# A change to a kernel

A Trainium2 kernel in Tile. Each change is traced through the code before it is run; then its result is given, and at the end why.

## The inputs

From the reference program:

~~~python
D_MODEL = 1024
BATCH = 1
SEQ = 1024
DEPTH = 1
DEC_BATCH = 8
DEC_SEQ = 16
PAST_LEN = 256
CHUNK = 64
Q_BLOCK = 2 * CHUNK
HEAD_DIM = 64
H_R = 8
H_F = 8
W_R = H_R * HEAD_DIM
W_F = H_F * HEAD_DIM
DECAY_LORA = 64
AAA_LORA = 64
GATE_LORA = 128
R_COLS = 3 * W_R + DECAY_LORA + AAA_LORA + GATE_LORA
F_COLS = 3 * W_F + H_F
G_COLS = 2 * D_MODEL
P_TOT = R_COLS + F_COLS + G_COLS
SPLIT_R = [W_R, 2 * W_R, 3 * W_R, 3 * W_R + DECAY_LORA, 3 * W_R + DECAY_LORA + AAA_LORA]
D_FF = -(-8 * D_MODEL // (3 * 256)) * 256
EPS = 1e-6
GN_EPS = 64e-5
SCALE = HEAD_DIM ** -0.5
kernel_name = "rwkv7_fox_gated_streaming_step"
_drawn_inputs = setup_inputs
def setup_inputs(seed: int = 0) -> dict:
    key = jax.random.key(seed)
    ks = iter(jax.random.split(key, 40))
    nrm = lambda shape, scale: jax.random.normal(next(ks), shape, jnp.float32) * scale
    uni = lambda shape, lo, hi: jax.random.uniform(next(ks), shape, jnp.float32, lo, hi)
    return {
        'x_prompt': nrm((BATCH, SEQ, D_MODEL), 1.0),
        'x_sample': nrm((DEC_BATCH, DEC_SEQ, D_MODEL), 1.0),
        'cache_fox_k': nrm((DEPTH, DEC_BATCH, PAST_LEN, H_F, HEAD_DIM), 1.0),
        'cache_fox_v': nrm((DEPTH, DEC_BATCH, PAST_LEN, H_F, HEAD_DIM), 1.0),
        'cache_fox_logf': jax.nn.log_sigmoid(3.0 + nrm((DEPTH, DEC_BATCH, PAST_LEN, H_F), 1.0)),
        'state_rwkv': nrm((DEPTH, DEC_BATCH, H_R, HEAD_DIM, HEAD_DIM), 0.5),
        'state_shift': nrm((DEPTH, DEC_BATCH, 1, R_COLS), 1.0),
        'norm1_g': 1.0 + nrm((DEPTH, D_MODEL), 0.1),
        'w_in': nrm((DEPTH, D_MODEL, P_TOT), D_MODEL ** -0.5),
        'rwkv_mu': uni((DEPTH, R_COLS), 0.0, 1.0),
        'rwkv_w0': uni((DEPTH, W_R), -6.5, -1.5),
        'rwkv_w2': nrm((DEPTH, DECAY_LORA, W_R), 0.1),
        'rwkv_a0': nrm((DEPTH, W_R), 0.1),
        'rwkv_a2': nrm((DEPTH, AAA_LORA, W_R), 0.5 * AAA_LORA ** -0.5),
        'rwkv_g2': nrm((DEPTH, GATE_LORA, W_R), GATE_LORA ** -0.5),
        'rwkv_k_k': 0.85 + nrm((DEPTH, W_R), 0.05),
        'rwkv_k_a': 1.0 + nrm((DEPTH, W_R), 0.05),
        'rwkv_r_k': nrm((DEPTH, H_R, HEAD_DIM), 0.1),
        'rwkv_lnx_g': 1.0 + nrm((DEPTH, W_R), 0.1),
        'rwkv_lnx_b': nrm((DEPTH, W_R), 0.01),
        'fox_bf': 3.0 + nrm((DEPTH, H_F), 0.5),
        'p_a': nrm((DEPTH, W_R, D_MODEL), W_R ** -0.5),
        'p_b': nrm((DEPTH, W_F, D_MODEL), W_F ** -0.5),
        'w_out': nrm((DEPTH, D_MODEL, D_MODEL), D_MODEL ** -0.5),
        'norm2_g': 1.0 + nrm((DEPTH, D_MODEL), 0.1),
        'w_gate': nrm((DEPTH, D_MODEL, D_FF), D_MODEL ** -0.5),
        'w_up': nrm((DEPTH, D_MODEL, D_FF), D_MODEL ** -0.5),
        'w_down': nrm((DEPTH, D_FF, D_MODEL), D_FF ** -0.5),
        'final_g': 1.0 + nrm((D_MODEL,), 0.1),
    }
def setup_inputs(seed=0):
    import zlib
    import numpy as np
    out = dict(_drawn_inputs(seed))
    spreads = {}
    factors = {'cache_fox_logf': 2.822, 'rwkv_lnx_b': 8.0}
    for name, (base, spread) in spreads.items():
        noise = np.random.default_rng([zlib.crc32(name.encode()), seed]).standard_normal(out[name].shape)
        drawn = base * np.exp(spread * noise) if base else spread * noise
        out[name] = __import__('jax').numpy.asarray(drawn.astype(out[name].dtype))
    for name, factor in factors.items():
        out[name] = (out[name] * factor).astype(out[name].dtype)
    return out
~~~

## The kernel

This version passes the check below. Parts that the changes do not touch are left out, as marked.

~~~python
import math
from contextlib import ExitStack
import concourse.bass as bass
import concourse.tile as tile
from concourse import mybir
from concourse._compat import with_exitstack
F32 = mybir.dt.float32
F32R = mybir.dt.float32r
BF16 = mybir.dt.bfloat16
AF = mybir.ActivationFunctionType
ALU = mybir.AluOpType
AX = mybir.AxisListType
PSUM = bass.MemoryType.PSUM
DRAM = bass.MemoryType.DRAM
P = 128
DM = 1024
NK = DM // P
SEQ = 1024
NB = 8
DT = 16
PAST = 256
NT = SEQ + NB * DT
NTT = NT // P
G = 384
NG = NT // G
# ... lines 26 to 29 left out
DFF = 2816
NF = DFF // P
# ... lines 32 to 37 left out
UT = 192
NUN = NT // UT
# ... lines 40 to 44 left out
NLO = 2
# ... lines 46 to 48 left out
def hybrid_kernel(ctx: ExitStack, tc: tile.TileContext, d, o):
    nc = tc.nc
    V, S, T, GP = nc.vector, nc.scalar, nc.tensor, nc.gpsimd
    mult, add, sub = ALU.mult, ALU.add, ALU.subtract
    def dma(out, in_):
        return nc.sync.dma_start(out, in_)
    def dma2(out, in_):
        nc.scalar.dma_start(out, in_)
    def pool(name, bufs=1, space=None, side=None, stack=ctx):
        kw = {}
        if space is not None:
            kw["space"] = space
        if side is not None:
            kw["side"] = side
        return stack.enter_context(tc.tile_pool(name=name, bufs=bufs, reuse_waits="tile", **kw))
    dram = pool("dram", 1, DRAM)
    u_s = dram.tile([RC, NT], F32, name="u_s")
    q_s = dram.tile([WR, NT], F32, name="q_s")
    k_s = dram.tile([WR, NT], F32, name="k_s")
    v_s = dram.tile([NT, WR], F32, name="v_s")
    g_s = dram.tile([2 * DM, NT], F32, name="g_s")
    oa_s = dram.tile([WR, NT], F32, name="oa_s")
# ... lines 71 to 76 stand in the diff
    ident = const.tile([P, P], F32, name="ident")
    GP.memset(ident, 0.0)
    GP.affine_select(out=ident, in_=ident, compare_op=ALU.not_equal, fill=1.0, base=0,
                     pattern=[[-1, P]], channel_multiplier=1)
    epsb = const.tile([P, 1], F32, name="epsb")
    GP.memset(epsb, EPS)
    def row_gain(pl, src, name):
        t_ = pl.tile([P, DM], F32, name=name, bufs=1)
        dma(t_, src.broadcast_to([P, DM]))
        return t_
    def xrow(i):
        if i < 8:
            return d["x_prompt"][0, i * P:(i + 1) * P, :]
        return d["x_sample"].rearrange("b t m -> (b t) m")
    def rstd_of(xt, junk):
        ss = small.tile([P, 1], F32, tag="ss", name="ss")
        S.activation(junk, xt, AF.Square, accum_out=ss)
        rs = small.tile([P, 1], F32, tag="rs", name="rs")
        S.activation(rs, ss, AF.Sqrt, scale=1.0 / DM, bias=epsb)
# ... lines 96 to 98 left out
    def norm_T(xt, hn, gbt, i, hi, lo, psp, pstag):
        rr = rstd_of(xt, hn)
        V.scalar_tensor_tensor(hn, in0=xt, scalar=rr, in1=gbt, op0=mult, op1=mult)
        turned(hn, i, hi, lo, psp, pstag)
    def turned(hn, i, hi, lo, psp, pstag):
        g, j = i // 3, (i % 3) * P
        for q in range(2):
            ps = psp.tile([P, 4, P], F32, tag=pstag, name="psn")
            for kk in range(4):
                k = 4 * q + kk
                T.transpose(ps[:, kk, :], hn[:, k * P:(k + 1) * P], ident)
            hs = hi[g][:, 4 * q:4 * q + 4, j:j + P]
            S.copy(hs, ps)
            V.tensor_tensor(lo[g][:, 4 * q:4 * q + 4, j:j + P], ps, hs.bitcast(F32), op=sub)
    raw_pool = []
    def load_w(wp, src, K, M, name, c0=0, hi=None, lo=None, eng=V):
        raw = (raw_pool or [wp])[0].tile([P, K, M], F32, tag="wraw", name="raw_" + name, bufs=wp_raw)
        dma(raw, src)
        if hi is None:
            hi = wp.tile([P, K, M], F32R, tag="hi", name="hi_" + name)
            lo = wp.tile([P, K, M], F32R, tag="lo", name="lo_" + name)
        S.copy(hi[:, :, c0:c0 + M], raw)
        eng.tensor_tensor(lo[:, :, c0:c0 + M], raw, hi[:, :, c0:c0 + M].bitcast(F32), op=sub)
        return hi, lo
    def mm3(ps, wh, wl, xh, xl, nk, k0=0, k1=None):
        for k in range(k0, nk if k1 is None else k1):
            T.matmul(ps, wh(k), xh(k), start=(k == 0), stop=False)
            T.matmul(ps, wh(k), xl(k), start=False, stop=False)
            r = T.matmul(ps, wl(k), xh(k), start=False, stop=(k == nk - 1))
        return r
    st1 = ExitStack()
    wp_raw = 1
    par = pool("par", 1, side="left", stack=st1)
    sth = ExitStack()
    hp = pool("hp", 1, side="right", stack=sth)
    wp1 = pool("wp1", 2, side="right", stack=sth)
    h_hi = [hp.tile([P, NK, G], F32R, name=f"hh{g}") for g in range(NG)]
    h_lo = [hp.tile([P, NK, G], F32R, name=f"hl{g}") for g in range(NG)]
    psg = pool("psg", 3, PSUM, side="right", stack=sth)
    stg = pool("stg", 2, side="right", stack=sth)
# ... lines 139 to 144 left out
    def parameters(pl):
        prow = pl.tile([46, P], F32, name="prow", bufs=1)
        r0 = 0
        for nm in ("rwkv_mu", "rwkv_w0", "rwkv_a0", "rwkv_k_k", "rwkv_k_a", "rwkv_lnx_g", "rwkv_lnx_b", "rwkv_r_k"):
            a = d[nm]
            a = a[0].rearrange("h e -> (h e)") if len(a.shape) == 3 else a[0]
            n = a.shape[0] // P
            dma(prow[r0:r0 + n, :], a.rearrange("(n p) -> n p", p=P))
            pcol[nm] = r0
            r0 += n
        sh_in = pl.tile([14 * NB, P], F32, name="sh_in", bufs=1)
        dma(sh_in, d["state_shift"][0, :, 0, :].rearrange("b (c p) -> (b c) p", p=P))
        pps = psg.tile([P, 512], F32, tag="gm", name="pps")
        T.transpose(pps[:, :r0], prow[:r0, :], ident[:r0, :r0])
        V.tensor_copy(prm[:, :r0], pps[:, :r0])
        V.tensor_scalar(omu, prm[:, 0:14], -1.0, 1.0, op0=mult, op1=add)
        V.tensor_scalar(oka, prm[:, pcol["rwkv_k_a"]:pcol["rwkv_k_a"] + 4], -1.0, 1.0, op0=mult, op1=add)
        shps = psg.tile([P, 512], F32, tag="gm", name="shps")
        T.transpose(shps[:, :14 * NB], sh_in, ident[:14 * NB, :14 * NB])
        V.tensor_copy(shT.rearrange("p c b -> p b c"), shps[:, :14 * NB].rearrange("p (b c) -> p b c", b=NB))
    def pc(nm, i):
        return prm[:, pcol[nm] + i:pcol[nm] + i + 1]
    pending = []
    emitted = set()
    def need(*items):
        while any(it not in emitted for it in items):
            D(1)
    def flush():
        while pending:
            pending.pop(0)()
    def w_in_tile(c0, M):
        return load_w(wp1, d["w_in"][0, :, c0:c0 + M].rearrange("(k p) m -> p k m", p=P), NK, M, f"c{c0}", eng=GP)
    ahead = []
    def gemm_fm(c0, M, evac, done=None):
        w = []
        cur = []
        ahead.append(lambda: w or w.extend(w_in_tile(c0, M)))
        def piece(g, q):
            if g == 0 and q == 0:
                ahead.pop(0)()
                if ahead and not first:
                    ahead[0]()
            if q == 0:
                cur[:] = [psg.tile([P, 512], F32, tag="gm", name="gm")]
            ps = cur[0]
            hi, lo = w
            newest[:] = [mm3(ps[:M, :G], lambda k: hi[:, k, :], lambda k: lo[:, k, :],
                             lambda k: h_hi[g][:, k, :], lambda k: h_lo[g][:, k, :], NK, q, q + 1)]
# ... lines 193 to 202 left out
        for _ in range(n):
            if fq:
                fq.pop(0)()
    def rwkv_tile(ct):
        mu, om = prm[:, ct:ct + 1], omu[:, ct:ct + 1]
        prev = []
        def evac(g, ps):
# ... lines 210 to 217 left out
            if g < 2:
                prev.append(par.tile([P, 1], F32, tag="cv", name="cv", bufs=4))
# ... lines 220 to 237 left out
    first = []
# ... lines 239 to 241 left out
    with tc.tile_pool(name="ph0", bufs=3, reuse_waits="tile", side="left") as ph0:
        g1B = None
        for i in range(NTT):
# ... lines 245 to 250 left out
            hn = ph0.tile([P, DM], F32, tag="hn", name="hn")
# ... lines 252 to 272 left out
    for h0 in (0, 64):
# ... lines 274 to 327 left out
    def W(us):
# ... lines 329 to 341 left out
    def unit_load(u_):
# ... lines 343 to 349 left out
        for ct in (12, 13):
            t_ = rp.tile([P, UT], F32, tag=f"lo{ct}", name=f"lo{ct}", bufs=NLO)
# ... lines 352 to 354 left out
    def prologue(u_, us, out):
# ... lines 356 to 359 left out
        kk = tt_()
# ... lines 361 to 364 left out
        for z in range(2):
            pw, pa_ = ms(), ms()
            for y in (2 * z, 2 * z + 1):
                cs = slice((y % 2) * UT, (y % 2 + 1) * UT)
                T.matmul(pw[:, cs], lw[0:64, y * P:(y + 1) * P], LT[0:64, :], start=True, stop=True)
                T.matmul(pa_[:, cs], lw[64:128, y * P:(y + 1) * P], LT[64:128, :], start=True, stop=True)
            for y in (2 * z, 2 * z + 1):
                cs = slice((y % 2) * UT, (y % 2 + 1) * UT)
# ... lines 373 to 375 left out
        for gs in HALF:
# ... lines 377 to 379 left out
        S.activation(kk, kk, AF.Exp, scale=-0.5)
        yield
        V.tensor_tensor(kk, kr, kk, op=mult)
# ... lines 383 to 386 left out
        V.tensor_tensor_scan(dd, rmask, sw, 0.0, op0=mult, op1=add)
# ... lines 388 to 394 left out
        V.tensor_tensor(sw, dd, sw, op=sub)
        e3 = tt_()
        S.activation(e3, dd, AF.Exp, scale=KAPPA)
        e1 = sw
        S.activation(e1, sw, AF.Exp, scale=-KAPPA)
        e2 = dd
        S.activation(e2, dd, AF.Exp, scale=-KAPPA)
# ... lines 402 to 412 left out
        for y in range(4):
            gs = slice(y * UT, (y + 1) * UT)
            V.tensor_scalar(k2[:, gs], a[:, gs], pc("rwkv_k_a", y), oka[:, y:y + 1], op0=mult, op1=add)
        V.tensor_tensor(uk, k2, uk, op=mult)
        k2 = uk
        V.tensor_tensor(a, a, e3, op=mult)
        rk = tt_()
        for y in range(4):
            gs = slice(y * UT, (y + 1) * UT)
# ... lines 422 to 424 left out
        for gs in HALF:
# ... lines 426 to 428 left out
        out.update(kk=kk, a=a, k2=k2, e1=e1, e2=e2, e3=e3, bv=bv, dmn=dmn, sc=sc, scs=scs)
    def epilogue(u_, yT, bv, LG):
        sq = tt_()
        for gs in HALF:
# ... lines 433 to 437 left out
        for gs in HALF:
# ... lines 439 to 441 left out
        S.activation(sq, sq, AF.Exp, scale=-0.5)
        V.tensor_tensor(yT, yT, sq, op=mult)
        for y in range(4):
            gs = slice(y * UT, (y + 1) * UT)
            V.tensor_scalar(yT[:, gs], yT[:, gs], pc("rwkv_lnx_g", y), pc("rwkv_lnx_b", y), op0=mult, op1=add)
        V.tensor_tensor(yT, yT, bv, op=add)
        yield
        for z, gs in enumerate(HALF):
# ... lines 450 to 454 left out
    def rwkv_unit(u_, us, nu, pre, last):
# ... lines 456 to 458 left out
        kk, a, k2, e1, e2, e3, bv, dmn, sc, scs = (
            pre[n] for n in ("kk", "a", "k2", "e1", "e2", "e3", "bv", "dmn", "sc", "scs"))
        nxt_pre, nxt, nus = {}, [], None
        def step(g):
            for x in g:
                next(x, None)
# ... lines 465 to 491 left out
        def masked(dst, src, c0, hs, eng=V):
# ... lines 493 to 517 left out
        for q in range(4):
            qs = slice(32 * q, 32 * q + 32)
            t0 = 32 * (q % 2)
# ... lines 521 to 525 left out
        X = inv_tile()
# ... lines 527 to 529 left out
        for s in range(15):
            n, m = 15 - s, s + 1
            tmp = rp.tile([P, P], F32, tag="tmp", name="tmp", bufs=2)
# ... lines 533 to 564 left out
        ps = ms()
# ... lines 566 to 572 left out
        ps, ps1 = ms(), ms()
# ... lines 574 to 586 left out
        for q, qs in enumerate(QS):
            t0 = 32 * (q % 2)
# ... lines 589 to 592 left out
        ps = ms()
# ... lines 594 to 598 left out
        for h0 in (0, 64):
            hi(S.copy, p1[h0 + 32:h0 + 64, :], ps[h0 + 32:h0 + 64, :NC12 * 32])
        W(1.5)
        ps = ms()
# ... lines 603 to 606 left out
        for h0 in (0, 64):
# ... lines 608 to 748 left out
    def forget_tile():
        x = lfp.tile([P, NTT * 8], F32, name="fx")
        e = lfp.tile([P, NTT * 8], F32, name="fe")
        y = lfp.tile([P, NTT * 8], F32, name="fy")
        def evac(g, ps):
# ... lines 754 to 756 left out
            def later():
                pt = psg.tile([P, 512], F32, tag="gm", name="lfps")
# ... lines 759 to 762 left out
        def finish():
# ... lines 764 to 776 left out
    def qkv_tile(kind, ct):
        c0 = FC0 + {"q": 0, "k": WR, "v": 2 * WR}[kind] + ct * P
        def evac(g, ps):
# ... lines 780 to 788 left out
            def later():
                pt = psg.tile([P, 3, P], F32, tag="gm", name="pt")
                for j in range(3):
                    T.transpose(pt[:, j, :], s_[:, j * P:(j + 1) * P], ident)
                t_ = stg.tile([P, 3, P], F32, tag="tg", name="tg")
# ... lines 794 to 823 left out
        for _ in prologue(0, us, pre):
# ... lines 825 to 830 left out
        for _ in last[0]:
# ... lines 832 to 836 left out
    shr = rp.tile([P, P], F32, tag="tmp", name="shr", bufs=2)[0:126, :]
# ... lines 838 to 844 left out
    stf = ExitStack()
    psf = pool("psf", 1, PSUM, side="left", stack=stf)
    with tc.tile_pool(name="cum", bufs=1, reuse_waits="tile", side="left") as fp:
        lr = fp.tile([8, SEQ], F32, name="lr8")
        for x in range(2):
            ps = psf.tile([P, 512], F32, tag="pt", name="lrp", bufs=2)
# ... lines 851 to 856 left out
        V.tensor_tensor_scan(cc, one, lr, 0.0, op0=mult, op1=add)
# ... lines 858 to 861 left out
        V.tensor_tensor(cl, cc, ch, op=sub)
# ... lines 863 to 883 left out
        kr = fx.tile([P, SEQ], F32, tag="raw", name=f"kr{h}", bufs=4)
# ... lines 885 to 890 left out
        qr = fx.tile([P, SEQ], F32, tag="raw", name=f"qr{h}", bufs=4)
# ... lines 892 to 897 left out
        qx = fx.tile([68, SEQ], F32, tag="raw", name=f"qx{h}", bufs=4)
# ... lines 899 to 901 left out
        kx = fx.tile([68, SEQ], F32, tag="raw", name=f"kx{h}", bufs=4)
# ... lines 903 to 910 left out
    def prompt_scores(i, ka, kb, qa, qb):
# ... lines 912 to 914 left out
        pt_ = fx.tile([P, 512 * nb], F32, tag=f"pp{nb}", name="pp", bufs=5)
        nm = fx.tile([P, nb], F32, tag=f"nm{nb}", name="nm", bufs=3)
        parts = []
        for b in range(nb):
            k0, k1 = b * 512, min(n, (b + 1) * 512)
# ... lines 920 to 935 left out
        for b, (ps, k0, k1, w) in enumerate(parts):
# ... lines 937 to 946 left out
    def prompt_pv(h, g, pts, vv, fill):
        ops = psf.tile([P, 512], F32, tag="o", name="ops", bufs=1)
# ... lines 949 to 951 left out
            ps = psf.tile([P, 512], F32, tag="pt", name="ptp", bufs=2)
# ... lines 953 to 973 left out
    def sample_constants():
# ... lines 975 to 977 left out
        for hf in range(2):
            dma(lfc[:, :, hf, :], d["cache_fox_logf"][0].rearrange("b (x p) h -> p b x h", p=P)[:, :, hf, :])
        for nm, src in (("c", lfc), ("n", lf[:, 8, :])):
            fh = fsc.tile(list(src.shape), F32R, name="lfh" + nm)
            fl = fsc.tile(list(src.shape), F32R, name="lfl" + nm)
            V.tensor_copy(fh, src)
            V.tensor_tensor(fl, src, fh.bitcast(F32), op=sub)
            lfq.append((fh, fl))
        GP.memset(qblk, 0.0)
        for c in range(4):
            for y in range(2):
                hs = slice(64 * y, 64 * y + 64)
                GP.tensor_copy(qblk[hs, c, :, y * DT:(y + 1) * DT], qn[hs, c, :].rearrange("p (b t) -> p b t", t=DT))
        tmp = fsc.tile([P, 512], F32, name="trt")
        GP.memset(tmp, 1.0)
        GP.memset(tmp[:, 384:512], 0.0)
        GP.affine_select(out=tmp[:, 256:384], in_=tmp[:, 256:384], compare_op=ALU.is_gt, fill=0.0, base=0,
                         pattern=[[-1, P]], channel_multiplier=1)
        GP.tensor_copy(trb, tmp)
# ... lines 997 to 1001 left out
        GP.memset(tmp[0:DT, :], 0.0)
        GP.affine_select(out=tmp[0:DT, 0:240], in_=tmp[0:DT, 0:240], compare_op=ALU.is_ge, fill=NEG, base=-112,
                         pattern=[[1, 240]], channel_multiplier=0)
        GP.affine_select(out=tmp[0:DT, 0:240], in_=tmp[0:DT, 0:240], compare_op=ALU.is_ge, fill=NEG, base=112,
                         pattern=[[-1, 240]], channel_multiplier=1)
        GP.tensor_copy(band, tmp[0:DT, 0:240])
        GP.tensor_copy(sel, ident[:DT, :DT].unsqueeze(1).broadcast_to([DT, 8, DT]))
    def branch_a(ct):
        w, cur = [], []
        def piece(g, q):
            cs = slice(ct * P, (ct + 1) * P)
            if g == 0 and q == 0:
                raw = pa.tile([P, 4, P], F32, tag="raw", name="raw_a", bufs=3)
                dma(raw, d["p_a"][0, :, cs].rearrange("(k p) m -> p k m", p=P))
                hi = pa.tile([P, 4, P], F32R, tag="hi", name="hi_a", bufs=3)
                lo = pa.tile([P, 4, P], F32R, tag="lo", name="lo_a", bufs=3)
                S.copy(hi, raw)
                GP.tensor_tensor(lo, raw, hi.bitcast(F32), op=sub)
                w[:] = [hi, lo]
            hi, lo = w
            oh, ol = oa[g]
            gsl = g_s[cs, g * G:(g + 1) * G]
            if q == 0:
                t_ = pa.tile([P, G], F32, tag="gt", name="ga", bufs=4)
                dma(t_, gsl)
                ps = psm.tile([P, 512], F32, tag="p", name="pm", bufs=3 - n_x)
                cur[:] = [t_, ps]
            t_, ps = cur
            newest[:] = [mm3(ps[:, :G], lambda k: hi[:, k, :], lambda k: lo[:, k, :],
# ... lines 1031 to 1033 left out
            V.tensor_tensor(t_, t_, ps[:, :G], op=mult)
            dma2(gsl, t_)
        return [lambda g=g, q=q: piece(g, q) for g in range(NG) for q in range(2)]
# ... lines 1037 to 1041 left out
    sta, stm = ExitStack(), ExitStack()
    nxt = head_load(0)
    for h in range(8):
        hd = nxt
        for g in range(2):
            pts = [prompt_scores(4 * g + j, *hd[:4]) for j in range(4)]
            prompt_pv(h, g, pts, *hd[4:], ())
            if g == 0 and h < 7:
                with tc.issue_after(turns[-2].ins) if h else ExitStack():
                    nxt = head_load(h + 1)
# ... lines 1052 to 1057 left out
        if h == raw_h:
            raw_pool.append(fx)
            wp_raw = 2
        if h == fox_h - 1:
            D(len(fq))
            flush()
            sth.close()
            fsc = pool("fsc", 1, side="right", stack=stm)
            psm = pool("psm", 1, PSUM, side="right", stack=stm)
            psx.append(pool("psx", 1, PSUM, side="right", stack=sta))
# ... lines 1068 to 1077 left out
            pa = pool("pa", 1, side="right", stack=sta)
            for x in range(NG):
                raw = pa.tile([P, 4, G], F32, tag="oraw", name="oraw", bufs=1)
                dma(raw, oa_s.rearrange("(k p) t -> p k t", p=P)[:, :, x * G:(x + 1) * G])
                hi = pa.tile([P, 4, G], F32R, name=f"oah{x}")
                lo = pa.tile([P, 4, G], F32R, name=f"oal{x}")
                S.copy(hi, raw)
                GP.tensor_tensor(lo, raw, hi.bitcast(F32), op=sub)
                oa.append((hi, lo))
            for ct in range(8):
                fq += branch_a(ct)
        if h == fox_h:
            sample_constants()
    D(len(fq))
    stx.close()
    sta.close()
# ... lines 1094 to 1101 stand in the diff
        return act.tile([P, NK, G], F32R, tag="act", name=name)
    def branch_b(g):
        w = G if g < 2 else SEQ - 2 * G
        raw = mo.tile([P, 4, G], F32, tag="oraw", name="oraw", bufs=1)
        GP.dma_start(raw[:, :, 0:w], ob_s.rearrange("(k p) t -> p k t", p=P)[:, :, g * G:g * G + w])
        hi = mo.tile([P, 4, G], F32R, tag="oh", name=f"obh{g}", bufs=2)
        lo = mo.tile([P, 4, G], F32R, tag="ol", name=f"obl{g}", bufs=2)
        S.copy(hi[:, :, 0:w], raw[:, :, 0:w])
        V.tensor_tensor(lo[:, :, 0:w], raw[:, :, 0:w], hi[:, :, 0:w].bitcast(F32), op=sub)
        if g == 2:
            S.copy(hi[:, :, w:], oT)
            V.tensor_tensor(lo[:, :, w:], oT, hi[:, :, w:].bitcast(F32), op=sub)
        m_hi[g], m_lo[g] = act_tile(f"mh{g}"), act_tile(f"ml{g}")
        ob[g] = (hi, lo)
    ob = {}
    m_hi, m_lo = [None] * NG, [None] * NG
    loads = []
    def merge(g):
        w, cur = [], []
        def piece(ct, q):
            if ct == 0 and q == 0:
                branch_b(g)
            if ct % 2 == 0 and q == 0:
                hi = wp2.tile([P, 4, 2 * P], F32R, tag="hi", name="hi_p")
                lo = wp2.tile([P, 4, 2 * P], F32R, tag="lo", name="lo_p")
                raw = wp2.tile([P, 4, 2 * P], F32, tag="wraw", name="raw_p", bufs=wp_raw)
                loads[:] = [dma(raw, d["p_b"][0, :, ct * P:(ct + 2) * P].rearrange("(k p) m -> p k m", p=P))]
                S.copy(hi, raw)
                GP.tensor_tensor(lo, raw, hi.bitcast(F32), op=sub)
                w[:] = [hi, lo]
            hi, lo = w
            cs = slice((ct % 2) * P, (ct % 2 + 1) * P)
            oh, ol = ob[g]
            if q == 0:
                gb = mo.tile([P, G], F32, tag="gt", name="gb", bufs=3)
                dma(gb, g_s[DM + ct * P:DM + (ct + 1) * P, g * G:(g + 1) * G])
                ta = mo.tile([P, G], F32, tag="ta", name="ta", bufs=3)
                dma(ta, g_s[ct * P:(ct + 1) * P, g * G:(g + 1) * G])
                ps = psm.tile([P, 512], F32, tag="p", name="pm", bufs=3 - n_x)
                cur[:] = [gb, ta, ps]
            gb, ta, ps = cur
            mm3(ps[:, :G], lambda k: hi[:, k, cs], lambda k: lo[:, k, cs],
# ... lines 1144 to 1147 left out
            V.tensor_tensor(gb, gb, ta, op=add)
            S.copy(m_hi[g][:, ct, :], gb)
            V.tensor_tensor(m_lo[g][:, ct, :], gb, m_hi[g][:, ct, :].bitcast(F32), op=sub)
        return [lambda ct=ct, q=q: piece(ct, q) for ct in range(8) for q in range(2)]
    def stream(b):
        kc = fs.tile([P, 2, WR], F32, tag="kc", name="kc", bufs=2)
        vc = fs.tile([P, 2, WR], F32, tag="vc", name="vc", bufs=2)
        with tc.issue_after(loads[0].ins) if loads and b > 1 else ExitStack():
            dma(kc, d["cache_fox_k"][0, b].rearrange("(x p) h e -> p x (h e)", p=P))
            dma(vc, d["cache_fox_v"][0, b].rearrange("(x p) h e -> p x (h e)", p=P))
        kcT = fs.tile([P, 4, 256], F32, tag="kcT", name="kcT", bufs=2)
        for c2 in range(2):
            ps = psf.tile([P, 512], F32, tag="pt", name="kps", bufs=2)
            for c in range(2):
                for x in range(2):
                    T.transpose(ps[:, (2 * c + x) * P:(2 * c + x + 1) * P],
                                kc[:, x, (2 * c2 + c) * P:(2 * c2 + c + 1) * P], ident)
            S.copy(kcT[:, 2 * c2:2 * c2 + 2, :], ps.rearrange("p (c t) -> p c t", c=2))
# ... lines 1166 to 1180 left out
        nm = fs.tile([P, 1], F32, tag="nms", name="nms", bufs=2)
        V.tensor_reduce(nm, sp[:, 0:384], axis=AX.X, op=ALU.max, negate=True)
        pr = fs.tile([P, 384], F32, tag="prs", name="prs", bufs=2)
        sm = fs.tile([P, 1], F32, tag="sms", name="sms", bufs=2)
        S.activation(pr, sp[:, 0:384], AF.Exp, bias=nm, accum_out=sm)
        rc = fs.tile([P, 1], F32, tag="rcs", name="rcs", bufs=2)
        V.reciprocal(rc, sm)
        V.tensor_scalar(pr, pr, rc, None, op0=mult)
        pp = psf.tile([P, 512], F32, tag="pt", name="ppt", bufs=2)
        for x in range(3):
            T.transpose(pp[:, x * P:(x + 1) * P], pr[:, x * P:(x + 1) * P], ident)
        pT = fs.tile([P, 3, P], F32, tag="pT", name="pT", bufs=2)
        V.tensor_copy(pT.rearrange("p x t -> p (x t)"), pp[:, 0:384])
        ops = psf.tile([P, 512], F32, tag="o", name="opss", bufs=1)
        for c in range(4):
            for y in range(2):
                h = 2 * c + y
                for x in range(3):
                    vv = vc[:, x, :] if x < 2 else vn
                    T.matmul(ops[64 * y:64 * y + 64, c * DT:(c + 1) * DT], vv[:, h * 64:(h + 1) * 64],
                             pT[:, x, h * DT:(h + 1) * DT], start=(x == 0), stop=(x == 2))
        S.copy(oT[:, :, b * DT:(b + 1) * DT], ops[:, 0:64].rearrange("p (c t) -> p c t", t=DT))
    for g in range(2):
        fq += merge(g)
    for b in range(NB):
        stream(b)
        D(smp_d[b])
    D(len(fq))
    stf.close()
# ... lines 1210 to 1229 stand in the diff
            S.activation(hn[:, 3 * Q:], x1[i][:, 3 * Q:], AF.Square, accum_out=ss)
            rs = small.tile([P, 1], F32, tag="rs", name="rs")
            S.activation(rs, ss, AF.Sqrt, scale=1.0 / DM, bias=part2[:, i:i + 1])
            rr = small.tile([P, 1], F32, tag="rr", name="rr")
            V.reciprocal(rr, rs)
# ... lines 1235 to 1241 stand in the diff
            for s in range(2):
                c0 = q * Q + s * P
                load_w(wp2, d["w_out"][0, :, c0:c0 + P].rearrange("(k p) m -> p k m", p=P), NK, P, "o",
                       c0=s * P, hi=hi, lo=lo)
            for i in range(NTT):
                g, j = i // 3, (i % 3) * P
                xt = wo.tile([P, Q], F32, tag="xq", name="xq", bufs=3)
                dma(xt, xrow(i)[:, q * Q:(q + 1) * Q])
                ps = pso.tile([P, 512], F32, tag="po", name="po", bufs=3)
                for k in range(NK):
                    mh, ml = m_hi[g][:, k, j:j + P], m_lo[g][:, k, j:j + P]
                    T.matmul(ps[:, :Q], mh, hi[:, k, :], start=(k == 0), stop=False)
                    T.matmul(ps[:, :Q], mh, lo[:, k, :], start=False, stop=False)
                    T.matmul(ps[:, :Q], ml, hi[:, k, :], start=False, stop=(k == NK - 1))
                V.tensor_tensor(x1[i][:, q * Q:(q + 1) * Q], ps[:, :Q], xt, op=add)
                if q == 2:
# ... lines 1258 to 1304 stand in the diff
        part, late = [None, None], []
        def finish(i, hf, xs, r):
# ... lines 1307 to 1315 stand in the diff
                GP.tensor_tensor(yo[:, cs], xs, gB[:, cs], op=mult)
            if hf == 0:
                V.tensor_scalar(bb, ss, 1.0 / DM, EPS, op0=mult, op1=add)
                return
            if late:
                with tc.issue_after(r.ins):
                    late.pop(0)()
            def scaled():
                rs = small.tile([P, 1], F32, tag="rs", name="rs")
                S.activation(rs, ss, AF.Sqrt, scale=1.0 / DM, bias=bb)
                rr = small.tile([P, 1], F32, tag="rr", name="rr")
                V.reciprocal(rr, rs)
                if i < 8:
                    V.tensor_scalar(yo, yo, rr, None, op0=mult)
                    dma(o["y_p"][0, i * P:(i + 1) * P, :], yo)
                    return
                ys = o["y_s"].rearrange("b t m -> (b t) m")
                S.activation(yo[:, 0:512], yo[:, 0:512], AF.Copy, scale=rr)
                V.scalar_tensor_tensor(yo[:, 512:], in0=xs, scalar=rr, in1=gB[:, 512:], op0=mult, op1=mult)
                dma2(ys[:, 0:512], yo[:, 0:512])
                dma(ys[:, 512:], yo[:, 512:])
# ... lines 1337 to 1349 stand in the diff
        "w_gate", "w_up", "w_down", "final_g"]
_OUTS = [("y_p", (1, 1024, 1024)), ("y_s", (8, 16, 1024)),
         ("k_p", (1, 1, 1024, 8, 64)), ("v_p", (1, 1, 1024, 8, 64)), ("lf_p", (1, 1, 1024, 8)),
         ("state_p", (1, 1, 8, 64, 64)), ("shift_p", (1, 1, 1, 1792)),
         ("k_s", (1, 8, 16, 8, 64)), ("v_s", (1, 8, 16, 8, 64)), ("lf_s", (1, 8, 16, 8)),
         ("state_s", (1, 8, 8, 64, 64)), ("shift_s", (1, 8, 1, 1792))]
def kernel(**inputs):
    import numpy as _np
    import concourse.bacc as _bacc
    import concourse.tile as _tile
    from concourse.bass_utils import run_bass_kernel_spmd as _run
    nc = _bacc.Bacc("TRN2", target_bir_lowering=False, num_devices=1)
# ... lines 1362 to 1371 left out
    return tuple(r.results[0][f"out_{name}"] for name, _ in _OUTS)
~~~

## The check

Each version is built for the chip and then run in the instruction-level simulator with its race detector on. The run must end, and the outputs must be finite and agree with the reference within bounds. A version can fail by a data race, a semaphore race, a deadlock, NaN or inf, wrong values, a read of memory that it has not written, or a refusal by the build. The simulator fills memory that was never written with NaN and refuses most reads of bytes that still belong to an earlier tile. Tile gives a tile its slot at its first write; tiles of one tag take their slots in the order in which the code first writes them, while other ready work may be reordered; a deadlock over slots is found when the kernel is built.

## Change 1, to the kernel above

~~~diff
--- before.py
+++ after.py
@@ -71,6 +71,9 @@
     ob_s = dram.tile([WR, NT], F32, name="ob_s")
     qa_s = dram.tile([8, 4, SEQ], F32, name="qa_s")
     ka_s = dram.tile([8, 4, SEQ], F32, name="ka_s")
+    x1_s = dram.tile([NT, DM], F32, name="x1_s")
+    h2_s = dram.tile([DM, NT], F32, name="h2_s")
+    a_s = dram.tile([DFF, NT], F32, name="a_s")
     const = pool("const", 1, side="left")
     small = pool("small", 4, side="left")
     lfp = pool("lfp", 1, side="left")
@@ -1094,8 +1097,9 @@
     st1.close()
     raw_pool.clear()
     wp_raw = 3
-    wp2 = pool("wp2", 3, side="left")
-    act = pool("act", 6, side="left")
+    stw = ExitStack()
+    wp2 = pool("wp2", 3, side="left", stack=stw)
+    act = pool("act", 6, side="left", stack=stw)
     fs = pool("fs", 1, side="right", stack=stm)
     mo = pool("mo", 1, side="right", stack=stm)
     def act_tile(name):
@@ -1210,20 +1214,15 @@
     fq += merge(2)
     D(len(fq))
     stm.close()
-    x1p = pool("x1p", 1, side="left")
+    x1p = pool("x1p", 1, side="left", stack=stw)
     x1 = [x1p.tile([P, DM], F32, name=f"x1_{i}") for i in range(NTT)]
     with tc.tile_pool(name="wo", bufs=2, reuse_waits="tile", side="right") as wo, \
             tc.tile_pool(name="pso", bufs=2, reuse_waits="tile", space=PSUM, side="left") as pso:
         Q = 256
         lag2 = 2
         gB = row_gain(wo, d["norm2_g"], "gB")
-        f_hi, f_lo = [None] * NG, [None] * NG
         part2 = wo.tile([P, NTT], F32, name="part2", bufs=1)
         def norm2(i):
-            g = i // 3
-            if i % 3 == 0:
-                f_hi[g] = act.tile([P, NK, G], F32R, tag="act", name=f"fh{g}")
-                f_lo[g] = act.tile([P, NK, G], F32R, tag="act", name=f"fl{g}")
             hn = wo.tile([P, DM], F32, tag="hn", name="hn2", bufs=3)
             GP.tensor_tensor(hn[:, 0:3 * Q], x1[i][:, 0:3 * Q], gB[:, 0:3 * Q], op=mult)
             ss = small.tile([P, 1], F32, tag="ss", name="ss")
@@ -1235,7 +1234,16 @@
             V.tensor_scalar(hn[:, 0:2 * Q], hn[:, 0:2 * Q], rr, None, op0=mult)
             S.activation(hn[:, 2 * Q:3 * Q], hn[:, 2 * Q:3 * Q], AF.Copy, scale=rr)
             V.scalar_tensor_tensor(hn[:, 3 * Q:], in0=x1[i][:, 3 * Q:], scalar=rr, in1=gB[:, 3 * Q:], op0=mult, op1=mult)
-            turned(hn, i, f_hi, f_lo, pso, "pt")
+            hT = wo.tile([P, NK, P], F32, tag="hT", name="hT", bufs=2)
+            for q in range(2):
+                ps = pso.tile([P, 4, P], F32, tag="pt", name="psn")
+                for kk in range(4):
+                    T.transpose(ps[:, kk, :], hn[:, (4 * q + kk) * P:(4 * q + kk + 1) * P], ident)
+                if q == 0:
+                    S.copy(hT[:, 0:4, :], ps)
+                else:
+                    V.tensor_copy(hT[:, 4:8, :], ps)
+            dma2(h2_s.rearrange("(k p) t -> p k t", p=P)[:, :, i * P:(i + 1) * P], hT)
         for q in range(4):
             hi = wo.tile([P, NK, Q], F32R, tag="hi", name="hi_o")
             lo = wo.tile([P, NK, Q], F32R, tag="lo", name="lo_o")
@@ -1258,47 +1266,192 @@
                     hn = wo.tile([P, DM], F32, tag="hn", name="hn2", bufs=3)
                     S.activation(hn[:, 0:3 * Q], x1[i][:, 0:3 * Q], AF.Square, accum_out=part2[:, i:i + 1])
                     V.tensor_scalar(part2[:, i:i + 1], part2[:, i:i + 1], 1.0 / DM, EPS, op0=mult, op1=add)
-                if q == 3 and i >= lag2:
-                    norm2(i - lag2)
+                if q == 3:
+                    dma2(x1_s[i * P:(i + 1) * P, :], x1[i])
+                    if i >= lag2:
+                        norm2(i - lag2)
         for i in range(NTT - lag2, NTT):
             norm2(i)
-    with tc.tile_pool(name="ff", bufs=4, reuse_waits="tile", side="right") as ff, \
-            tc.tile_pool(name="psu", bufs=2, reuse_waits="tile", space=PSUM, side="right") as psu:
-        gB = ff.tile([P, DM], F32, name="gF", bufs=1)
+    stw.close()
+    CT = ((0, 256), (512, 320))
+    OPS = ("b11", "t2", "b21", "t3", "t1", "t4", "b22")
+    SEQ7 = (("a11", "b11"), ("s2", "t2"), ("a12", "b21"), ("s3", "t3"), ("s1", "t1"), ("a22", "t4"), ("s4", "b22"))
+    KH = NK // 2
+    stf = ExitStack()
+    wr = pool("wr", 1, side="left", stack=stf)
+    ring = 14
+    def w_op(name):
+        return (wr.tile([P, KH, P], F32R, tag="w", name=name + "h", bufs=ring),
+                wr.tile([P, KH, P], F32R, tag="w", name=name + "l", bufs=ring))
+    def split(hl, src):
+        S.copy(hl[0], src)
+        V.tensor_tensor(hl[1], src, hl[0].bitcast(F32), op=sub)
+        return hl
+    def w_ops(nm, f):
+        raws = [wr.tile([P, KH, 2 * P], F32, tag="raw", name="raw_" + nm, bufs=3) for _ in range(2)]
+        for x in range(2):
+            dma(raws[x], d[nm][0, x * 512:(x + 1) * 512, f * P:(f + 2) * P].rearrange("(k p) m -> p k m", p=P))
+        a11, a21 = raws[0][:, :, 0:P], raws[0][:, :, P:2 * P]
+        a12, a22 = raws[1][:, :, 0:P], raws[1][:, :, P:2 * P]
+        w = {n: w_op(n) for n, _ in SEQ7}
+        split(w["a11"], a11)
+        def rest(order):
+            for n in order:
+                if n == "s1":
+                    V.tensor_tensor(a22, a21, a22, op=add)
+                    split(w[n], a22)
+                elif n == "s3":
+                    V.tensor_tensor(a21, a11, a21, op=sub)
+                    split(w[n], a21)
+                elif n == "s2":
+                    V.tensor_tensor(a11, a22, a11, op=sub)
+                    split(w[n], a11)
+                elif n == "s4":
+                    V.tensor_tensor(a12, a12, a11, op=sub)
+                    split(w[n], a12)
+                else:
+                    split(w[n], dict(a12=a12, a22=a22)[n])
+        return w, rest
+    xo = pool("xo", 1, side="left", stack=stf)
+    X = {}
+    for n in OPS:
+        X[n] = [[xo.tile([P, KH, w], F32R, name=f"{n}{z}{c}") for c, (t0, w) in enumerate(CT)] for z in ("h", "l")]
+    tp = pool("tp", 1, side="right", stack=stf)
+    psa = pool("psa", 1, PSUM, side="right", stack=stf)
+    def x_ops(c):
+        t0, w = CT[c]
+        hv = h2_s.rearrange("(k p) t -> p k t", p=P)
+        b = {}
+        for n in ("b11", "b21", "b12", "b22"):
+            b[n] = tp.tile([P, KH, 320], F32, tag="b", name=n, bufs=4)
+            k0, h0 = KH * (n[1] == "2"), t0 + w * (n[2] == "2")
+            dma(b[n][:, :, 0:w], hv[:, k0:k0 + KH, h0:h0 + w])
+        v = {n: t_[:, :, 0:w] for n, t_ in b.items()}
+        def put(n, src):
+            split((X[n][0][c], X[n][1][c]), src)
+        put("b11", v["b11"])
+        yield
+        put("b21", v["b21"])
+        yield
+        V.tensor_tensor(v["b11"], v["b12"], v["b11"], op=sub)
+        put("t1", v["b11"])
+        put("b22", v["b22"])
+        yield
+        V.tensor_tensor(v["b12"], v["b22"], v["b12"], op=sub)
+        V.tensor_tensor(v["b22"], v["b22"], v["b11"], op=sub)
+        put("t2", v["b22"])
+        yield
+        put("t3", v["b12"])
+        yield
+        V.tensor_tensor(v["b21"], v["b21"], v["b22"], op=sub)
+        put("t4", v["b21"])
+    def prod(ps, a, b, c):
+        (ah, al), (bh, bl) = a, (X[b][0][c], X[b][1][c])
+        for k in range(KH):
+            T.matmul(ps, ah[:, k, :], bh[:, k, :], start=(k == 0), stop=False)
+            T.matmul(ps, ah[:, k, :], bl[:, k, :], start=False, stop=False)
+            T.matmul(ps, al[:, k, :], bh[:, k, :], start=False, stop=(k == KH - 1))
+    acts = {}
+    class Seven:
+        def __init__(self, nm, f, c):
+            self.nm, self.f, self.c, self.w = nm, f, c, CT[c][1]
+            self.t = {}
+        def tmp(self, n):
+            t_ = tp.tile([P, 320], F32, tag=n, name=n, bufs=1 if n == "y" else 2)
+            self.t[n] = t_[:, :self.w]
+            return self.t[n]
+        def out(self, i, j, a, b):
+            key = (self.f + i, self.c)
+            w = self.w
+            if self.nm == "w_gate":
+                if key not in acts:
+                    acts[key] = tp.tile([P, 640], F32, tag="g", name="act", bufs=4)
+                g = acts[key][:, j * w:(j + 1) * w]
+                V.tensor_tensor(g, a, b, op=add)
+                S.activation(g, g, AF.Silu)
+                return
+            g = acts[key][:, j * w:(j + 1) * w]
+            t_ = self.tmp("y")
+            V.tensor_tensor(t_, a, b, op=add)
+            V.tensor_tensor(g, g, t_, op=mult)
+        def leave(self, i):
+            if self.nm == "w_up":
+                t0, w = CT[self.c]
+                f = self.f + i
+                dma2(a_s[f * P:(f + 1) * P, t0:t0 + 2 * w], acts.pop((f, self.c))[:, 0:2 * w])
+        def step(self, n, W):
+            a, b = SEQ7[n]
+            ps = psa.tile([P, 512], F32, tag="m", name="m", bufs=8)[:, :self.w]
+            prod(ps, W[a], b, self.c)
+            t = self.t
+            if n == 0:
+                S.copy(self.tmp("m1"), ps)
+            elif n == 1:
+                V.tensor_tensor(self.tmp("u2"), t["m1"], ps, op=add)
+            elif n == 2:
+                self.out(0, 0, t["m1"], ps)
+            elif n == 3:
+                V.tensor_tensor(self.tmp("u3"), t["u2"], ps, op=add)
+            elif n == 4:
+                V.tensor_tensor(t["u2"], t["u2"], ps, op=add)
+                self.out(1, 1, t["u3"], ps)
+            elif n == 5:
+                self.out(1, 0, t["u3"], ps)
+                self.leave(1)
+            else:
+                self.out(0, 1, t["u2"], ps)
+                self.leave(0)
+    WORD = ("a22", "s1", "s3", "s2", "a12", "s4")
+    for f in range(0, NF, 2):
+        for nm in ("w_gate", "w_up"):
+            w, rest = w_ops(nm, f)
+            sv = [Seven(nm, f, c) for c in range(2)]
+            if f == 0 and nm == "w_gate":
+                gens = [x_ops(0), x_ops(1)]
+                for c in range(2):
+                    for _ in gens[c]:
+                        pass
+                    if c == 0:
+                        rest(WORD)
+                    for n in range(7):
+                        sv[c].step(n, w)
+                continue
+            rest(WORD)
+            for n in range(7):
+                for c in range(2):
+                    sv[c].step(n, w)
+    stf.close()
+    with tc.tile_pool(name="fd", bufs=1, reuse_waits="tile", side="left") as fd, \
+            tc.tile_pool(name="psd", bufs=4, reuse_waits="tile", space=PSUM, side="left") as psd, \
+            tc.tile_pool(name="fy", bufs=1, reuse_waits="tile", side="right") as fy:
+        nbw = 7
+        x1 = [fy.tile([P, DM], F32, name=f"x1_{i}") for i in range(NTT)]
+        gB = fy.tile([P, DM], F32, name="gF")
         dma(gB, d["final_g"].unsqueeze(0).broadcast_to([P, DM]))
-        def gate_up(f):
-            ah = ff.tile([P, NT], F32R, tag="ah", name="ah")
-            al = ff.tile([P, NT], F32R, tag="al", name="al")
-            cs = slice(f * P, (f + 1) * P)
-            ws = [load_w(wp2, d[n][0, :, cs].rearrange("(k p) m -> p k m", p=P), NK, P, n) for n in ("w_gate", "w_up")]
-            for g in range(NG):
-                gs = slice(g * G, (g + 1) * G)
-                pp = []
-                for x, (hi, lo) in enumerate(ws):
-                    ps = psu.tile([P, 512], F32, tag=f"gu{x}", name=f"gu{x}")
-                    mm3(ps[:, :G], lambda k: hi[:, k, :], lambda k: lo[:, k, :],
-                        lambda k: f_hi[g][:, k, :], lambda k: f_lo[g][:, k, :], NK)
-                    pp.append(ps)
-                sl = ff.tile([P, G], F32, tag="sl", name="sl", bufs=2)
-                S.activation(sl, pp[0][:, :G], AF.Silu)
-                V.tensor_tensor(sl, sl, pp[1][:, :G], op=mult)
-                S.copy(ah[:, gs], sl)
-                V.tensor_tensor(al[:, gs], sl, ah[:, gs].bitcast(F32), op=sub)
-            return ah, al
-        def down(fs_, acts, done=None):
-            ws = [load_w(wp2, d["w_down"][0, f * P:(f + 1) * P, :].rearrange("p (k m) -> p k m", m=P), NK, P, "d") for f in fs_]
+        def down_ops(f):
+            raw = fd.tile([P, DM], F32, tag="wraw", name="raw_d", bufs=2)
+            dma(raw, d["w_down"][0, f * P:(f + 1) * P, :])
+            ar = fd.tile([P, NT], F32, tag="araw", name="raw_act", bufs=2)
+            dma(ar, a_s[f * P:(f + 1) * P, :])
+            wh = fd.tile([P, DM], F32R, tag="wh", name="hi_d", bufs=nbw)
+            wl = fd.tile([P, DM], F32R, tag="wl", name="lo_d", bufs=nbw)
+            ah = fd.tile([P, NT], F32R, tag="ah", name="ah", bufs=nbw)
+            al = fd.tile([P, NT], F32R, tag="al", name="al", bufs=nbw)
+            split((wh, wl), raw)
+            split((ah, al), ar)
+            return wh, wl, ah, al
+        def down(ops, done=None):
+            n = len(ops)
             for i in range(NTT):
+                ts_ = slice(i * P, (i + 1) * P)
                 for hf in range(2):
-                    ps = psu.tile([P, 512], F32, tag="dn", name="dn", bufs=3)
-                    n = len(fs_)
-                    for x in range(n):
-                        ah, al = acts[x][0][:, i * P:(i + 1) * P], acts[x][1][:, i * P:(i + 1) * P]
-                        wh = ws[x][0].rearrange("p k m -> p (k m)")[:, hf * 512:(hf + 1) * 512]
-                        wl = ws[x][1].rearrange("p k m -> p (k m)")[:, hf * 512:(hf + 1) * 512]
-                        T.matmul(ps, ah, wh, start=(x == 0), stop=False)
-                        T.matmul(ps, ah, wl, start=False, stop=False)
-                        T.matmul(ps, al, wh, start=False, stop=(x == n - 1))
-                    xs = x1[i][:, hf * 512:(hf + 1) * 512]
+                    cs = slice(hf * 512, (hf + 1) * 512)
+                    ps = psd.tile([P, 512], F32, tag="dn", name="dn")
+                    for x, (wh, wl, ah, al) in enumerate(ops):
+                        T.matmul(ps, ah[:, ts_], wh[:, cs], start=(x == 0), stop=False)
+                        T.matmul(ps, ah[:, ts_], wl[:, cs], start=False, stop=False)
+                        T.matmul(ps, al[:, ts_], wh[:, cs], start=False, stop=(x == n - 1))
+                    xs = x1[i][:, cs]
                     r = V.tensor_tensor(xs, xs, ps, op=add)
                     if done is not None:
                         done(i, hf, xs, r)
@@ -1307,9 +1460,9 @@
             cs = slice(hf * 512, (hf + 1) * 512)
             if hf == 0:
                 part[0] = small.tile([P, 1], F32, tag="bb", name="bb")
-                part[1] = ff.tile([P, DM], F32, tag="yo", name="yo", bufs=3)
+                part[1] = fy.tile([P, DM], F32, tag="yo", name="yo", bufs=3)
             bb, yo = part
-            jk = ff.tile([P, 512], F32, tag="jk", name="jk", bufs=1)
+            jk = fy.tile([P, 512], F32, tag="jk", name="jk", bufs=1)
             ss = small.tile([P, 1], F32, tag="ss", name="ss")
             S.activation(jk, xs, AF.Square, accum_out=ss)
             if i < 8 or hf == 0:
@@ -1337,13 +1490,17 @@
             late.append(scaled)
             if i == 8:
                 late.pop(0)()
-        prev = None
-        for f in range(0, NF, 2):
-            cur = ([f, f + 1], [gate_up(f), gate_up(f + 1)])
-            if prev is not None:
-                down(*prev)
-            prev = cur
-        down(*prev, finish)
+        groups, f = [], 0
+        for n in (2, 4, 4, 4, 4, 4):
+            groups.append(range(f, f + n))
+            f += n
+        cur = [down_ops(f) for f in groups[0]]
+        for i in range(NTT):
+            dma(x1[i], x1_s[i * P:(i + 1) * P, :])
+        for x in range(len(groups)):
+            nxt = [down_ops(f) for f in groups[x + 1]] if x + 1 < len(groups) else None
+            down(cur, finish if nxt is None else None)
+            cur = nxt
 _INS = ["x_prompt", "x_sample", "cache_fox_k", "cache_fox_v", "cache_fox_logf", "state_rwkv", "state_shift",
         "norm1_g", "w_in", "rwkv_mu", "rwkv_w0", "rwkv_w2", "rwkv_a0", "rwkv_a2", "rwkv_g2", "rwkv_k_k",
         "rwkv_k_a", "rwkv_r_k", "rwkv_lnx_g", "rwkv_lnx_b", "fox_bf", "p_a", "p_b", "w_out", "norm2_g",
~~~

### Trace

1. The diff in order.
- DRAM: new `x1_s` [1152,1024], `h2_s` [1024,1152], `a_s` [2816,1152].
- `wp2`, `act`, `x1p` move to a new stack `stw`, closed after the `wo` block.
- `norm2`: `f_hi`/`f_lo` are gone; `hT` (tag "hT", 2 slots) is filled from two `pso` "pt" tiles and sent to `h2_s`. At q == 3, `x1[i]` is sent to `x1_s`.
- New gate/up phase: pools `wr`, `xo` (left), `tp` (right), `psa` (PSUM, tag "m", 8 slots); seven products per 2x2 block.
- New down phase: pools `fd`, `psd`, `fy`; groups 2,4,4,4,4,4 on 7 slots per tag; `finish` takes `yo`, `jk` from `fy`.

2. `x1_s`. At q=3 the add into `x1[i][:, 768:1024]` precedes `dma2(x1_s[i * P:(i + 1) * P, :], x1[i])`; columns of q=0..2 came in earlier passes. Rows for i=0..8 cover 1152. Reload is `dma(x1[i], x1_s[...])` into `fy` tiles. Store is on the scalar queue, load on sync. The Trainium skill says queues give no order and the completion semaphore must be waited for; Tile makes that wait from the tracked accesses to the DRAM tile. Closed.

3. `h2_s`. For i, q=0 writes `hT[:, 0:4, :]` and q=1 `hT[:, 4:8, :]`, so the tile is whole. Destination view is [128,8,128] at columns i*128. The trailing loop runs norm2(7), norm2(8), so columns reach 1152. `x_ops` reads [128,4,w]: c=0 takes 0..255 and 256..511; c=1 takes 512..831 and 832..1151. All are written. Each transpose lands in its own 128 columns of a bank and nothing accumulates.

4. Is the block algebra right? With A = W^T: `a11` = first 128 outputs, k half 0; `a21` = `raws[0][:, :, P:2 * P]`, second outputs, k half 0; `a12`, `a22` from k half 1. For `b`, `n[1]` picks the k half and `n[2]` the token half. WORD: a22 is split raw; a22 <- a21+a22 = S1; a21 <- a11-a21 = S3; a11 <- S1-a11 = S2; a12 split raw; a12 <- a12-S2 = S4. `a11` was split in `w_ops` before any overwrite. Right.

5. `x_ops`: b11 and b21 split raw; b11 <- b12-b11 = T1; b22 split raw; b12 <- b22-b12 = T3; b22 <- b22-T1 = T2; t2 and t3 put; b21 <- b21-T2, which is minus the usual T4. So the a22 product must be added.

6. `step`: n0 m1=P(a11,b11). n1 u2=m1+S2T2. n2 C11=m1+a12b21. n3 u3=u2+S3T3. n4 u2+=S1T1, then C22 = `u3`+S1T1. n5 C21 = u3+a22(b21-T2). n6 C12 = u2+S4b22. Check C12: m1+S2T2+S1T1+S4b22 is the standard form, and u2 has S1T1 by then. C22 = u3+S1T1 is also standard. n5's plus agrees with step 5. `out(i, j)` writes row block f+i, half j. Values are right; the extra rounding is a few fp32-like units from the three-term split.

7. `acts`. Gate makes keys (f,0),(f,1),(f+1,0),(f+1,1): 4 tiles on 4 slots. Up multiplies in place: row f+1 is done at n5 (`leave(1)`), row f at n6 (`leave(0)`). For c=0 the store is columns 0:512, for c=1 512:1152. At f=2 the first gate write waits for a store already emitted. The last trip, f=20, writes rows 2560..2815. `a_s` is full.

8. Slots. "w": 14 tiles per `w_ops`; the next set's first write is emitted after every step of the previous set, so waits go backwards only. "raw": 3 slots, 2 per call; the second of the next call waits on the previous `rest`, emitted earlier. m1, u2, u3: one per c, 2 slots. "y": one slot, used then dead. "b": 4 slots; the c=1 loads follow all generator work of c=0.

9. PSUM. `psf`, `psm` and `pso` are closed before `psa`; 8 banks of 2 KiB fill PSUM exactly. Each product has its own tile and starts with `start=(k == 0)`, so no second group clears its bits. Width 256 or 320 fits a bank. Each vector op reads one PSUM operand. The GpSimd op in norm2 reads SBUF only.

10. SBUF in gate/up, per partition. `wr`: 14*2048 + 3*4096 = 40960. `xo`: 7 ops * 2 * (256+320)*4*4 = 129024. `tp`: 4*5120 + 4*2560 + 6*1280 + 1280 = 39680. Sum 209664. The Trainium skill's SBUF page gives 224-16, about 208 KiB, so about 3,200 remain for `const`, `small`, `lfp`. Seen there: ident 512, epsb 32 padded, `small` ss/rs/rr/bb 4*4*32 = 512, fx/fe/fy 3*288 = 864; `lf`, if there, 288. About 2208, leaving about 1,000. Some allocations are in left-out lines, so a full total cannot be formed; the seen ones fit.

11. SBUF in `wo`, with hT: wp2 36864, act 73728, x1p 36864, hi/lo 32768, xq 3072, gB 4096, hn 12288, hT 8192, part2 64. Sum 207936; about 4,900 remain, more than in step 10. Down: fd 8192+9216+57344+64512 = 139264; fy 36864+4096+12288+2048 = 55296. Sum 194560. Fits.

12. Down slots: is 4+4 on 7 a deadlock? Groups 2+4 = 6 fit. Next, `nxt` of four is emitted before `down(cur)`; live are 8, slots 7. The eighth `wh`'s first write needs the first tile of `cur`, released by matmuls of `down(cur)` emitted later. Do those matmuls need the eighth tile? `down(cur)` reads only `cur`, `psd` and `x1`; its adds are vector work with no link to the blocked splits. Slots go in first-write order within one tag, while other ready work may be moved ahead, so the matmuls and adds go past the blocked copy. Raw slots: the blocked raw and ar hold one of two each, and `down(cur)` loads nothing. No cycle. When `finish` runs, `nxt` is None and nothing is blocked on scalar.

13. Groups sum to 22 = NF, ranges 0-1, 2-5, ..., 18-21. `ah[:, ts_]` is [128,128], `wh[:, cs]` [128,512]; x=0 starts, x=n-1 stops. `x1` gets every group's sum, and `finish` sees the final one. Its `late` deferral keeps one older `yo` and `bb`, within 3 and 4 slots.

14. Stacks: left order is wp2, act, x1p, closed in reverse by `stw` after `pso` and `wo`; then wr, xo; then fd. Right: tp, psa, then fy. Nested order holds. The reassigned `stf` was closed before. `X` names such as b11h0 are distinct, as `hh{g}` are, so each has its own slot.

15. Weighing. No fault followed. The riskiest access is the eighth `wh` write against `down(cur)`, closed by `down` reading only `ops`; next is the margin of about 3,200 bytes of step 10, where the seen tiles fit. Expected: the version passes; should it fail, a build refusal for space or a slot deadlock comes first.

Verdict before the run: it passes the check (chance of passing: 82 in 100).

### Result

The version passed the check. It also gave the right result on a Trainium2 chip.

## Why change 1 passed

A near version deadlocked:

~~~text
DeadlockException: Deadlock detected!
Tile y_14793 (needed by I-14794, InstTensorTensor from kernel.py::1386) is waiting for a slot of tag 'c' of pool 'tp' (bufs=6); all of that tag's slots are held by m1_14679, m1_14694, u2_14709, u2_14724, u3_14764, u3_14778.
Tile mB_14942 (needed by I-14943, InstMatmult from kernel.py::1350) is waiting for a slot of tag 'B0' of pool 'psa' (bufs=1); all of that tag's slots are held by mB_14696.
Tile mB_14957 (needed by I-14958, InstMatmult from kernel.py::1350) is waiting for a slot of tag 'B1' of pool 'psa' (bufs=1); all of that tag's slots are held by mB_14711.
[cut]
~~~

From that version to this one (the hunks that bear on the fault; 2 others are left out):

~~~diff
--- before.py
+++ after.py
@@ -1345,45 +1346,33 @@
         V.tensor_tensor(v["b21"], v["b21"], v["b22"], op=sub)
         put("t4", v["b21"])
-    def prod(ps, a, b, c, first):
+    def prod(ps, a, b, c):
         (ah, al), (bh, bl) = a, (X[b][0][c], X[b][1][c])
         for k in range(KH):
-            T.matmul(ps, ah[:, k, :], bh[:, k, :], start=(first and k == 0), stop=False)
+            T.matmul(ps, ah[:, k, :], bh[:, k, :], start=(k == 0), stop=False)
             T.matmul(ps, ah[:, k, :], bl[:, k, :], start=False, stop=False)
             T.matmul(ps, al[:, k, :], bh[:, k, :], start=False, stop=(k == KH - 1))
-    SEQ7 = (("a11", "b11"), ("s2", "t2"), ("a12", "b21"), ("s3", "t3"), ("s1", "t1"), ("a22", "t4"), ("s4", "b22"))
     acts = {}
     class Seven:
         def __init__(self, nm, f, c):
             self.nm, self.f, self.c, self.w = nm, f, c, CT[c][1]
-            self.ps = [None] * 3
             self.t = {}
-        def bank(self, x):
-            if self.ps[x] is None:
-                self.ps[x] = psa.tile([P, 512], F32, tag=f"{'ABC'[x]}{self.c}", name=f"m{'ABC'[x]}")
-            return self.ps[x][:, :self.w]
         def tmp(self, n):
-            t_ = tp.tile([P, 320], F32, tag="c", name=n, bufs=6)
+            t_ = tp.tile([P, 320], F32, tag=n, name=n, bufs=1 if n == "y" else 2)
             self.t[n] = t_[:, :self.w]
             return self.t[n]
-        def out(self, i, j, psum=None, a=None, b=None):
+        def out(self, i, j, a, b):
             key = (self.f + i, self.c)
             w = self.w
             if self.nm == "w_gate":
-                if j == 0 and key not in acts:
+                if key not in acts:
                     acts[key] = tp.tile([P, 640], F32, tag="g", name="act", bufs=4)
                 g = acts[key][:, j * w:(j + 1) * w]
-                if psum is not None:
-                    S.activation(g, psum, AF.Silu)
-                else:
-                    V.tensor_tensor(g, a, b, op=add)
-                    S.activation(g, g, AF.Silu)
+                V.tensor_tensor(g, a, b, op=add)
+                S.activation(g, g, AF.Silu)
                 return
             g = acts[key][:, j * w:(j + 1) * w]
-            if psum is not None:
-                V.tensor_tensor(g, g, psum, op=mult)
-            else:
-                t_ = self.tmp("y")
-                V.tensor_tensor(t_, a, b, op=add)
-                V.tensor_tensor(g, g, t_, op=mult)
+            t_ = self.tmp("y")
+            V.tensor_tensor(t_, a, b, op=add)
+            V.tensor_tensor(g, g, t_, op=mult)
         def leave(self, i):
             if self.nm == "w_up":
@@ -1393,26 +1382,25 @@
         def step(self, n, W):
             a, b = SEQ7[n]
-            x = (0, 1, 0, 1, 2, 1, 2)[n]
-            ps = self.bank(x)
-            prod(ps, W[a], b, self.c, n in (0, 1, 4))
+            ps = psa.tile([P, 512], F32, tag="m", name="m", bufs=8)[:, :self.w]
+            prod(ps, W[a], b, self.c)
+            t = self.t
             if n == 0:
                 S.copy(self.tmp("m1"), ps)
             elif n == 1:
-                V.tensor_tensor(self.tmp("u2"), self.t["m1"], ps, op=add)
+                V.tensor_tensor(self.tmp("u2"), t["m1"], ps, op=add)
             elif n == 2:
-                self.out(0, 0, psum=ps)
+                self.out(0, 0, t["m1"], ps)
             elif n == 3:
-                V.tensor_tensor(self.tmp("u3"), self.t["m1"], ps, op=add)
+                V.tensor_tensor(self.tmp("u3"), t["u2"], ps, op=add)
             elif n == 4:
-                if (self.f + 1, self.c) not in acts:
-                    acts[(self.f + 1, self.c)] = tp.tile([P, 640], F32, tag="g", name="act", bufs=4)
-                self.out(1, 1, a=self.t["u3"], b=ps)
+                V.tensor_tensor(t["u2"], t["u2"], ps, op=add)
+                self.out(1, 1, t["u3"], ps)
             elif n == 5:
-                self.out(1, 0, a=self.t["m1"], b=ps)
+                self.out(1, 0, t["u3"], ps)
                 self.leave(1)
             else:
-                self.out(0, 1, a=self.t["u2"], b=ps)
+                self.out(0, 1, t["u2"], ps)
                 self.leave(0)
-    WORD = ("s1", "s3", "s2", "a12", "a22", "s4")
+    WORD = ("a22", "s1", "s3", "s2", "a12", "s4")
     for f in range(0, NF, 2):
         for nm in ("w_gate", "w_up"):
~~~

The phase could most easily have broken in the `tp` temporaries at step n = 4 of a `w_up` unit. By then each of the two column sets has written its own `m1`, `u2` and `u3`, and `out` also needs `y`. The passing code gives every name its own tag: `tag=n, name=n, bufs=1 if n == "y" else 2`. Then `y` never competes with a live partial sum, and it is dead after `V.tensor_tensor(g, g, t_, op=mult)`.

The near version had `tag="c", name=n, bufs=6`. Its message names six holders: two `m1`, two `u2`, two `u3`. At n = 4, `y_14793` needs a seventh slot. `m1` is still to be read at n = 5 and `u2` at n = 6. The first `u3` is read by the very add that writes `y`. No slot can come free.

The `mB` waits on `B0` and `B1` are likely downstream: bank B is last read at n = 5, behind the blocked `y`, so the next unit cannot take it.

The new lifetimes also ease it: `m1` now ends at n = 2. Either way, the separate `y` slot breaks this cycle.

The deciding rule, that when all of a tag's slots are held a first write waits until a tile of its tag is released, comes from the check's description and the message.

The trace in hindsight. The forecast was right. Step 8 decided the near version's danger: `m1`, `u2`, `u3` "one per c, 2 slots" and `y` "one slot, used then dead". It named no last reads; these are n = 2 for `m1`, n = 6 for `u2`, n = 5 for `u3`. Step 15 ranked the eighth `wh` as riskiest instead.

The sums 209664, 207936 and 194560 hold, with about 3,200 and about 4,900 bytes left in the first two.

Step 10 rested on left-out allocations, and step 6's rounding size was a guess. The pass shows that the tiles fit and that the error stays within the bounds, though not its size; it also shows that the matmuls move ahead of the blocked copy in step 12. The chip run also gave the right result.

To carry over. When several temporaries are put on one tag, count those still to be read at the moment the next one is first written, over all interleaved units. If that next write itself reads one of the holders, that holder's slot cannot serve it.
